# A change to a kernel

A Trainium2 kernel in raw Bass. Each change is traced through the code before it is run; then its result is given, and at the end why.

## The inputs

From the reference program:

~~~python
D_MODEL = 1024
BATCH = 1
SEQ = 256
DEPTH = 2
F32 = jnp.float32
RMS_EPS = 1e-6
NEG = -1e30
N_ATTN_HEADS = 8
ATTN_HEAD_DIM = 64
ATTN_WIDTH = N_ATTN_HEADS * ATTN_HEAD_DIM
REL_BUCKETS = 32
REL_MAX_DIST = 1024
SSD_HEADS = 24
SSD_HEAD_DIM = 64
SSD_INNER = SSD_HEADS * SSD_HEAD_DIM
SSD_GROUPS = 4
SSD_STATE = 128
SSD_CONV = 4
SSD_CHUNK = 128
SSD_XBC = SSD_INNER + 2 * SSD_GROUPS * SSD_STATE
SWA_KV_HEADS = 2
SWA_WINDOW = 128
SWA_BLOCK = 128
GDN_HEADS = 12
GDN_HEAD_DIM = 128
GDN_INNER = GDN_HEADS * GDN_HEAD_DIM
GDN_CONV = 4
GDN_CHUNK = 64
MOBA_BLOCK = 256
MOBA_TOPK = 3
MOBA_QBLOCK = 128
FFN_DIM = 2816
FFN_CONV = 3
MIX_WIDTH = SSD_INNER + ATTN_WIDTH
AB_SIZES = (SSD_INNER, SSD_XBC, SSD_HEADS, ATTN_WIDTH, SWA_KV_HEADS * ATTN_HEAD_DIM, SWA_KV_HEADS * ATTN_HEAD_DIM)
AB_COLS = sum(AB_SIZES)
AB_SPLITS = tuple(int(v) for v in np.cumsum(AB_SIZES)[:-1])
CD_COLS = sum(CD_SIZES)
CD_SPLITS = tuple(int(v) for v in np.cumsum(CD_SIZES)[:-1])
~~~

The reference program's inputs, by name, type and shape:

~~~text
x: float32 [1, 256, 1024]
c: float32 [1, 1024]
rel_bias: float32 [32, 8]
norm_w: float32 [2, 4, 1024]
ada_w: float32 [2, 1024, 6144]
ada_b: float32 [2, 6144]
ab_w_in: float32 [1, 1024, 4888]
ab_w_out: float32 [1, 2048, 1024]
ssd_conv_w: float32 [1, 4, 2560]
ssd_conv_b: float32 [1, 2560]
ssd_dt_bias: float32 [1, 24]
ssd_a_log: float32 [1, 24]
ssd_d: float32 [1, 24]
ssd_norm_w: float32 [1, 1536]
swa_sinks: float32 [1, 8]
cd_w_in: float32 [1, 1024, 7704]
cd_w_out: float32 [1, 2048, 1024]
gdn_conv_w: float32 [1, 4, 4608]
gdn_dt_bias: float32 [1, 12]
gdn_a_log: float32 [1, 12]
gdn_norm_w: float32 [1, 128]
ffn_w_up: float32 [2, 1024, 5632]
ffn_conv_w: float32 [2, 3, 5632]
ffn_conv_b: float32 [2, 5632]
ffn_w_down: float32 [2, 2816, 1024]
~~~

## The kernel

This version passes the check below. Parts that the changes do not touch are left out, as marked.

~~~python
from contextlib import ExitStack
import numpy as np
import concourse.bass as bass
from concourse import mybir
F32 = mybir.dt.float32
F32R = mybir.dt.float32r
ACT = mybir.ActivationFunctionType
ALU = mybir.AluOpType
AX = mybir.AxisListType
ds = bass.ds
P = 128
D_MODEL, SEQ = 1024, 256
# ... lines 13 to 21 left out
XBC_T, ZT, GQ_T, MIX_T = 20, 12, 36, 16
def layout():
    parts, n = {}, 0
    for name, count in (("dt0", 1), ("conv0", XBC_T), ("q0", 4), ("k0", 1), ("v0", 1), ("z0", ZT), ("out0", MIX_T),
                        ("up0", 2 * FT), ("down0", FT), ("dt1", 1), ("conv1", GQ_T), ("q1", 4), ("k1", 4), ("v1", 4),
                        ("z1", ZT), ("out1", MIX_T), ("up1", 2 * FT), ("down1", FT)):
# ... lines 28 to 51 left out
def constants():
# ... lines 53 to 64 left out
    for lv in range(LEVELS):
        b = 1 << lv
        m = (s // (2 * b) == t // (2 * b)) & (s // b % 2 == 0) & (t // b % 2 == 1)
        c[:, CST["level"] + lv * GC:CST["level"] + (lv + 1) * GC] = m
# ... lines 69 to 83 left out
def build(nc, w_dram, ada_dram, x_dram, prm_dram, row_dram, cst_dram, bucket_dram, rel_dram, scratch, out_dram):
    with ExitStack() as ctx:
# ... lines 86 to 127 left out
        zs = sb("zs", [P, ZT, SEQ], at=arena + 36 * KB)
# ... lines 129 to 158 left out
        y_ssd = sb("y_ssd", [P, ZT, SEQ], at=at_lo)
        y_sq = sb("y_sq", [P, 2, 3, SEQ], at=arena + 64 * KB)
        y_mix = sb("y_mix", [P, ZT, SEQ], at=arena)
# ... lines 162 to 225 left out
        g_decay_mm, g_diff, g_decay, g_gram_mm, g_gram = (
            sem(n) for n in ("gdn_decay_mm", "gdn_diff", "gdn_decay", "gdn_gram_mm", "gdn_gram"))
        i_off, i_y_mm, i_y, i_y_bd, i_z_mm, i_zt_mm, i_inv, i_bd = (
# ... lines 229 to 245 left out
        def bank_id(n):
            name = next(q for q, (n0, cnt) in PARTS.items() if n0 <= n < n0 + cnt)
            if name == "z1":
# ... lines 249 to 251 left out
        before = {n: max((m for m in freed if m < n and bank_id(m) == bank_id(n)), default=None) for n in freed}
# ... lines 253 to 285 left out
        last_copy = {q: freed[PARTS[q][0] + PARTS[q][1] - 1][1] for q in ("k0", "v0", "z0", "k1", "v1", "z1")}
# ... lines 287 to 324 left out
            def stream(n0, end):
                if end - n0 >= 4:
                    with sp.Fori(0, (end - n0) // 4) as i:
                        for j in range(4):
                            load_w(n0 + j, i)
                for n in range(n0 + (end - n0) // 4 * 4, end):
                    load_w(n)
# ... lines 332 to 422 left out
        def _(pe):
# ... lines 424 to 464 left out
            def project(name, some=None, done=0):
                n0 = PARTS[name][0]
                def step(k, i, j):
                    if isinstance(k, int) and k < done:
                        return
                    n = n0 + j
                    if before[n] is not None:
                        s, at, per = freed[before[n]]
                        pe.wait_ge(s, 4 * per * i + at)
                    for a in range(2):
                        pe.wait_ge(w_split, 8 * i + 2 * n + a + 1)
                        hi, lo, _ = w_half(n, a)
                        for q in range(4):
                            t = 4 * a + q
                            for p_, (u, v) in enumerate(((hi, h_hi), (hi, h_lo), (lo, h_hi))):
                                last = mm(banks[n][:, 0:SEQ], u[:, q], v[:, t], t == 0 and p_ == 0, t == 7 and p_ == 2)
                        last.then_inc(w_used, 1)
                    if name[:-1] == "conv" and isinstance(k, int) and k == 1:
                        turn_dt(int(name[-1]))
                    ada_with(name, k)
                if some is None:
                    units(pe, name, step)
                else:
                    for k in some:
                        step(k, 0, k)
            def project_values(some):
                n0, cnt = PARTS["v1"]
                for k in some:
# ... lines 493 to 559 left out
            def attention(layer):
# ... lines 561 to 578 left out
                if layer == 0:
                    project("z0", some=(0,))
                    for m in range(3):
                        ada_unit(22 + 2 * m, PB[3])
                        ada_unit(23 + 2 * m, PB[3])
                        if m < 2:
                            project("z0", some=(m + 1,))
# ... lines 586 to 631 left out
            def ssd():
# ... lines 633 to 655 left out
                project("z0", some=(3,))
# ... lines 657 to 662 left out
                for n in range(12):
                    b, h0 = n // 6, 4 * (n % 6)
                    if n >= 2:
                        pe.wait_ge(d_decay, n - 1)
                    for q in range(4):
                        col = S("da", 24 * b + h0 + q, 1)
                        last = mm(AB[n % 2][:, q * P:q * P + P], bc(col, P, P), C("triu"))
                    last.then_inc(d_decay_mm, 1)
                    if n < 8:
                        project("z0", some=(4 + n,))
                    for m in ((24 + n,) if n in (6, 7) else (16 + 2 * n, 17 + 2 * n) if n >= 8 else ()):
                        ada_unit(m, PB[3])
                    if n:
                        ssd_outputs(n - 1)
                ssd_outputs(11)
                for g in range(SSD_G):
                    pe.wait_ge(d_sq, g + 1)
                    for k in range(3):
                        last = column_sums(AB[0], y_sq[:, g % 2, k], 2 * g, g == 0 and k == 0, g == 3 and k == 2)
                    last.then_inc(d_sum, 1)
                pe.wait_ge(d_inv, 1)
                for g in range(SSD_G):
                    last = spread_rows(PB[g // 2][:, (g % 2) * SEQ:(g % 2 + 1) * SEQ], S("group_inv", 2 * g, 2))
                    if g % 2:
                        last.then_inc(d_spread, 1)
            def stacks(out, a, b, m):
                for q in range(8):
                    for j in range(2):
                        last = mm(out[j * GC:j * GC + GC, q * GC:q * GC + GC], a(8 * m + q)[:, j * GC:j * GC + GC], b(8 * m + q))
                return last
            def lengths(n):
                pe.wait_ge(n_sq, n + 1)
                for q in range(2):
                    last = column_sums(PB[2], g_sq[:, n % 3, q], 4 * n + 2 * q, n == 0 and q == 0, n == 11 and q == 1)
                last.then_inc(n_sum, 1)
            def unit_lengths():
                pe.wait_ge(n_inv, 1)
                pe.wait_ge(bias_ready, 2)
                for n in range(12):
                    if n >= 4:
                        pe.wait_ge(n_unit, n - 3)
                    for q in range(2):
                        last = spread_rows(AB[n % 4][:, q * SEQ:q * SEQ + SEQ], S("l2_inv", 4 * n + 2 * q, 2))
                    last.then_inc(n_spread, 1)
                pe.wait_ge(gate_ready, 2)
                either = [bc(C("same_chunk", j * GC, 1), P, P) for j in range(2)]
                for q, summed in enumerate([C("triu_chunk"), C("same_chunk")] + either):
                    last = mm(PB[2][:, 24 * q:24 * q + 24], summed, S("da", 0, 24))
                last.then_inc(g_cum_mm, 1)
                pe.wait_ge(n_unit, 12)
            def gdn():
                pe.wait_ge(g_cum, 1)
                for n in range(6):
                    if n >= 2:
                        pe.wait_ge(g_decay, n - 1)
                    for q in range(4):
                        last = mm(PB[n % 2][:, q * P:q * P + P], bc(S("da", 4 * n + q, 1), P, P), C("triu_chunk"))
                    last.then_inc(g_decay_mm, 1)
                pe.wait_ge(n_unit, 12)
                for n in range(6):
                    if n >= 4:
                        pe.wait_ge(k_copied, n - 3)
                    for q in range(4):
                        b, h = (4 * n + q) // GH, (4 * n + q) % GH
                        last = pe.transpose(AB[n % 4][:, q * P:q * P + P], conv1[:, 12 + h, b * P:b * P + P], C("ident"))
                    last.then_inc(k_turned, 1)
                pe.wait_ge(k_copied, 6)
                for m in range(3):
                    for w, rhs in ((0, 12), (1, 0)):
                        bank = 2 * m + w
                        if bank >= 4:
                            pe.wait_ge(g_gram, bank - 3)
                        for q in range(8):
                            b, h = (8 * m + q) // GH, (8 * m + q) % GH
                            for j in range(2):
                                t = slice(b * P + j * GC, b * P + j * GC + GC)
                                last = mm(AB[bank % 4][j * GC:j * GC + GC, q * GC:q * GC + GC], conv1[:, 12 + h, t],
                                          conv1[:, rhs + h, t])
                        last.then_inc(g_gram_mm, 1)
                of, iv, it = (lambda s: off_bd[:, s]), (lambda s: inv[:, s]), (lambda s: inv_t[:, s])
                it_bd, sy, sy_bd = (lambda s: inv_t_bd[:, s]), (lambda s: step_y[:, s]), (lambda s: step_y_bd[:, s])
# ... lines 744 to 760 stand in the diff
                            stacks(BANKS[3 + m], it_bd, sy, m).then_inc(i_z_mm, 1)
                        pe.wait_ge(i_y_bd, at)
                        stacks(BANKS[m], sy_bd, it, m).then_inc(i_zt_mm, 1)
                pe.wait_ge(i_inv, 3 * LEVELS)
                pe.wait_ge(g_scaled, 4)
                def ks(n):
                    c, g = SCAN[n]
                    if not c:
                        return
                    pe.wait_ge(c_state, 3 * (c - 1) + g + 1)
                    if n >= 4:
                        pe.wait_ge(c_resid, n)
                    for q in range(4):
                        h = 4 * g + q
                        last = mm(BANKS[0][(c % 2) * GC:(c % 2) * GC + GC, q * GD:q * GD + GD],
                                  conv1[:, 12 + h, c * GC:c * GC + GC], state[:, h])
                    last.then_inc(c_ks_mm, 1)
                def tr(n):
                    c, g = SCAN[n]
                    b, r = c // 2, slice((c % 2) * GC, (c % 2) * GC + GC)
                    pe.wait_ge(c_resid, n + 1)
                    if n >= 2:
                        pe.wait_ge(c_vnew, n - 1)
                    for q in range(4):
                        h = 4 * g + q
                        last = mm(BANKS[2 + n % 2][r, q * GD:q * GD + GD], inv_t[:, b * GH + h], resid[:, c % 2, n % 2, q])
                    last.then_inc(c_tr_mm, 1)
                def ou(n):
                    c, g = SCAN[n]
                    b, r = c // 2, slice((c % 2) * GC, (c % 2) * GC + GC)
                    pe.wait_ge(c_vnew, n + 1)
                    if n >= 2:
                        pe.wait_ge(c_o, n - 1)
                    for q in range(4):
                        h = 4 * g + q
                        o = BANKS[4 + n % 2][r, q * GD:q * GD + GD]
                        if c:
                            mm(o, conv1[:, h, c * GC:c * GC + GC], state[:, h], True, False)
                        last = mm(o, attn_t[:, b * GH + h], v_new[:, c % 2, g, q], not c, True)
                    last.then_inc(c_o_mm, 1)
                    if c == 3:
                        return
                    if n >= 2:
                        pe.wait_ge(c_state, n - 1)
                    for q in range(4):
                        last = mm(BANKS[6 + n % 2][:, q * GD:q * GD + GD], k_tok[:, b, 4 * g + q], v_new[:, c % 2, g, q])
                    last.then_inc(c_u_mm, 1)
                for n in range(len(SCAN) + 2):
                    if n < len(SCAN):
                        ks(n)
                    if 0 <= n - 1 < len(SCAN):
                        tr(n - 1)
                    if n >= 2:
                        ou(n - 2)
                for n, (g, b) in enumerate(OUT_STEPS):
                    pe.wait_ge(o_scaled, n + 1)
                    if n >= 3:
                        pe.wait_ge(o_mixed, n - 2)
                    for q in range(4):
                        last = pe.transpose(PB[1 + n % 3][:, q * P:q * P + P], o_tok[:, b, 4 * g + q], C("ident"))
                    last.then_inc(o_turned, 1)
            pe.wait_ge(in_landed[0], 16)
            pe.wait_ge(in_landed[1], 16)
            for g in range(PRM_G):
                last = pe.transpose(PB[g // 4][:, (g % 4) * P:(g % 4 + 1) * P], prm_rows[:, g, :], C("ident"))
            last.then_inc(prm_turned, 1)
            pe.wait_ge(c_ready, 1)
            for m in range(16):
                if m not in ADA_SUMMED:
                    ada_unit(m, PB[3], first=m == 0)
                elif m % 2 == 0:
                    ada_sums(m, PB[3])
                if m == 9:
                    turn_x(0, 0, range(4))
                    turn_x(0, 1, range(4))
            pe.wait_ge(in_landed[4], 32)
            pe.wait_ge(rel_ones, 1)
            for v in range(2):
                last = mm(PB[1 + v][0:AH, 0:384], rel[0:33, :], bucket[0:33, v, :])
            last.then_inc(vec_mm, 1)
            pe.wait_ge(vec_copied, 1)
            project_first(PARTS["dt0"][0], 0)
            project("conv0")
            bias_tiles(0)
            pe.wait_ge(conv_taps, 3 * XBC_T)
            project("q0")
            project("k0")
            project("v0")
# ... lines 849 to 855 left out
            project("up0", done=1)
# ... lines 857 to 861 left out
            project("conv1")
            bias_tiles(1)
            pe.wait_ge(conv_taps, 3 * (XBC_T + GQ_T))
            for k in range(4):
                project("q1", some=(k,))
                lengths(2 * k)
                lengths(2 * k + 1)
            for k in range(4):
                project("k1", some=(k,))
# ... lines 871 to 881 left out
            project("up1", done=1)
            accumulate(3, g_ready, FT, lambda k: k)
        @block.scalar
        def _(act):
# ... lines 886 to 899 left out
            def stream(name, before=None, after=None, some=None):
                n0, cnt = PARTS[name]
                def step(k, i, j):
                    n = n0 + j
                    if name in POSTS:
                        if isinstance(k, int) and k == cnt - 1:
                            return
                        round_half(n + 2, 0, i)
                        round_half(n + 2, 1, i)
                        if isinstance(k, int) and k == (11 if cnt == MIX_T else 17):
                            gain_rows(POSTS.index(name))
                        return
                    round_half(n + 2, 0, i)
                    if before is not None:
                        act.wait_ge(w_used, 8 * i + 2 * n + 2)
                        act.nop(nofuse=True)
                        before(k, i, j, banks[n][:, 0:SEQ])
                    round_half(n + 2, 1, i)
                    if after is not None and j:
                        after(k - 1, i, j - 1)
                if some is None:
                    units(act, name, step)
                else:
                    for k in some:
                        step(k, 0, k)
                if after is not None:
                    after(cnt - 1, 0, cnt - 1)
# ... lines 927 to 1014 left out
            def attention(layer):
                n8 = AH * layer
                if layer:
                    stream("v1", some=(0, 1))
# ... lines 1019 to 1026 left out
                if layer == 0:
                    stream("z0", copy_z, some=(0, 1, 2))
                else:
                    stream("v1", some=(2, 3))
# ... lines 1031 to 1041 left out
                    act.activation(probs_t[:, h % 2], AB[h % 3][:, 0:384], ACT.Copy).then_inc(s_copied, 1)
                    if h % 2 == 1 and h >= 3:
                        attention_out(layer, h // 2 - 1)
                attention_out(layer, 3)
            def attention_out(layer, t):
                act.wait_ge(s_out, AH * layer + 2 * t + 2)
                act.activation(a_hi[:, 18 + t], O_BANK[t % 2][:, 0:SEQ], ACT.Copy).then_inc(s_rounded, 1)
            def gates(layer):
                n = 48 if layer == 0 else 24
                heads = (SSD_H, GH)[layer]
                act.wait_ge(gate_abs, layer + 1)
                act.activation(S("e", 0, n), S("abs", 0, n), ACT.Exp, scale=-1.0).then_inc(gate_exp, 1)
                act.activation(S("a", 0, heads), rows[:, ROW[f"a_log{layer}"]:ROW[f"a_log{layer}"] + heads], ACT.Exp).then_inc(gate_exp, 1)
                act.activation(S("be", 0, 24), S("bx", 0, 24), ACT.Exp, scale=-1.0).then_inc(gate_exp, 1)
                act.wait_ge(gate_ln, layer + 1)
                act.activation(S("ln", 0, n), S("u", 0, n), ACT.Ln).then_inc(gate_exp, 1)
            def copy_z(k, i, j, ps):
                act.activation(zs[:, k], ps, ACT.Copy).then_inc(copied, 1)
            def z_to_silu(k, i, j, ps):
                act.activation(zs[:, k], ps, ACT.Silu).then_inc(copied, 1)
            def silu_z():
                act.wait_ge(copied, last_copy["z0"])
                for g in range(4):
                    act.activation(zs[:, 3 * g:3 * g + 3], zs[:, 3 * g:3 * g + 3], ACT.Silu).then_inc(z_silu, 1)
            def ssd():
                flat = lambda ap: ap.rearrange("p a b -> p (a b)")
                def item(m, dst, width=512):
                    act.wait_ge(d_item_mm, m + 1)
                    act.activation(dst, AB[m % 4][:, 0:width], ACT.Copy).then_inc(d_item, 1)
                gates(0)
                for m in range(6):
                    item(m, xs_tok[:, m // 3, 512 * (m % 3):512 * (m % 3) + 512])
                item(6, flat(b_tok[:, :, :]))
                for b in range(NB):
                    item(7 + b, flat(cb[:, b]))
                act.wait_ge(d_cum, 1)
                act.activation(S("tail", 0, 24), S("tail", 0, 24), ACT.Exp).then_inc(d_tail, 1)
                stream("z0", copy_z, some=(3,))
                for g in range(SSD_G):
                    item(9 + g, h_in[:, 384 * g:384 * g + 384], 384)
                for n in range(12):
                    act.wait_ge(d_diff, n + 1)
                    if n >= 6:
                        act.wait_ge(d_y_mm, n - 1)
                        act.activation(flat(cexp[:, n % 2]), AB[n % 2][:, :], ACT.Exp)
                    act.activation(flat(lmat[:, n % 2]), flat(lmat[:, n % 2]), ACT.Exp).then_inc(d_decay, 1)
                    if n < 8:
                        stream("z0", copy_z, some=(4 + n,))
                silu_z()
                for g in range(SSD_G):
                    act.wait_ge(d_gated, g + 1)
                    if g >= 2:
                        act.wait_ge(d_sum, g - 1)
                    act.activation(y_sq[:, g % 2], y_ssd[:, 3 * g:3 * g + 3], ACT.Square).then_inc(d_sq, 1)
                act.wait_ge(d_sum, SSD_G)
                act.activation(S("group_rms", 0, 8), AB[0][:, 0:8], ACT.Sqrt, bias=EPS, scale=1.0 / 384).then_inc(d_root, 1)
                act.wait_ge(ada_added, 40)
                for g in range(SSD_G):
                    act.wait_ge(d_mix, g + 1)
                    act.activation(a_hi[:, 3 * g:3 * g + 3], y_mix[:, 3 * g:3 * g + 3], ACT.Copy).then_inc(d_rounded, 1)
            def square(n):
                if n >= 3:
                    act.wait_ge(n_sum, n - 2)
                act.activation(g_sq[:, n % 3], conv1[:, 2 * n:2 * n + 2], ACT.Square).then_inc(n_sq, 1)
            def lengths():
                gates(1)
                act.wait_ge(g_cum, 1)
                act.activation(S("tail", 0, 24), S("tail", 0, 24), ACT.Exp).then_inc(g_tail, 1)
                for j in range(2):
                    act.activation(S(f"tot{j}", 0, 24), S(f"tot{j}", 0, 24), ACT.Exp).then_inc(g_tot, 1)
            def gdn():
                flat = lambda ap: ap.rearrange("p a b -> p (a b)")
                for n in range(6):
                    act.wait_ge(g_diff, n + 1)
                    act.activation(flat(egc[:, 4 * n:4 * n + 4]), PB[n % 2][:, :], ACT.Exp)
                    d_ = flat(dec[:, 4 * n:4 * n + 4])
                    act.activation(d_, d_, ACT.Exp).then_inc(g_decay, 1)
                halves = (slice(0, GC), slice(GC, P))
                def transposed_bd(at, m):
                    act.wait_ge(i_inv, at)
# ... lines 1122 to 1127 stand in the diff
                for lv in range(1, LEVELS):
                    for m in range(3):
                        s8 = slice(8 * m, 8 * m + 8)
                        act.wait_ge(i_y_mm, 3 * lv + m + 1)
                        if lv < LEVELS - 1:
                            act.activation(flat(step_y[:, s8]), BANKS[m][:, :], ACT.Copy).then_inc(i_y, 1)
                        if lv == 1 and m == 0:
                            act.wait_ge(zeroed, 3)
# ... lines 1136 to 1143 stand in the diff
                for n, (c, g) in enumerate(SCAN):
                    b, r = c // 2, slice((c % 2) * GC, (c % 2) * GC + GC)
                    act.wait_ge(c_o_mm, n + 1)
                    for q in range(4):
                        act.activation(o_sq[r, b, 4 * g + q], BANKS[4 + n % 2][r, q * GD:q * GD + GD], ACT.Square,
                                       accum_out=S("o_rms", b * GH + 4 * g + q, 1, r.start, r.stop)).then_inc(o_sqd, 1)
                    act.activation(o_tok[r, b, 4 * g:4 * g + 4], BANKS[4 + n % 2][r, :].rearrange("p (a d) -> p a d", a=4),
                                   ACT.Copy).then_inc(c_o, 1)
                act.wait_ge(o_sqd, 48)
                act.activation(S("o_rms", 0, 24), S("o_rms", 0, 24), ACT.Sqrt, bias=EPS, scale=1.0 / GD).then_inc(o_root, 1)
                for n, (g, b) in enumerate(OUT_STEPS):
                    act.wait_ge(o_mixed, n + 1)
                    act.activation(a_hi[:, 4 * g:4 * g + 4, b * P:b * P + P], o_t[:, n % 3], ACT.Copy).then_inc(o_rounded, 1)
            def key0(k, i, j, ps):
                for kv in range(2):
                    for half in range(2):
                        last = act.activation(att_k[half * AD:half * AD + AD, kv], ps[kv * AD:kv * AD + AD], ACT.Copy)
                last.then_inc(copied, 1)
            def values(k, i, j, ps):
                act.activation(v_rows[:, :], ps, ACT.Copy).then_inc(v0_copied, 1)
            def turned_values():
                act.wait_ge(v0_turned, 1)
                act.activation(att_v[:, :, 0:P], banks[PARTS["v0"][0]][:, SEQ:2 * SEQ].rearrange("p (b c) -> p b c", b=NB),
                               ACT.Copy).then_inc(copied, 1)
            def mixer(layer):
                stream(f"dt{layer}", lambda k, i, j, ps: act.activation(dt_rows[:, :], ps, ACT.Copy).then_inc(dt_copied, 1))
                conv(layer)
                for q in range(4):
                    if q == 0:
                        act.wait_ge(hankel_mm, layer + 1)
                        if layer == 0:
                            act.wait_ge(bias_vec_stored, 16)
                    last = act.activation(bias[:, 2 * q:2 * q + 2].rearrange("p a b -> p (a b)"), AB[q][:, :], ACT.Copy)
                last.then_inc(bias_ready, 1)
                query = lambda k, i, j, ps: act.activation(att_q[:, j], ps, ACT.Copy, scale=AD ** -0.5).then_inc(copied, 1)
                if layer == 0:
                    stream("q0", query)
                    stream("k0", key0)
                else:
                    act.wait_ge(conv_done, XBC_T + GQ_T)
                    square(0)
                    square(1)
                    square(2)
                    for k in range(8):
                        if k < 4:
                            stream("q1", query, some=(k,))
                        else:
                            stream("k1", copy_unit(ACT.Copy, lambda k: att_k[:, k]), some=(k - 4,))
                        for n in (2 * k + 3, 2 * k + 4):
                            if n < 12:
                                square(n)
                        if k == 6:
                            act.wait_ge(n_sum, 12)
                            act.activation(S("l2", 0, 48), PB[2][:, 0:48], ACT.Sqrt, bias=EPS).then_inc(n_root, 1)
                    lengths()
                if layer == 0:
                    stream("v0", values)
                    turned_values()
                attention(layer)
                (ssd, gdn)[layer]()
                stream(f"out{layer}")
            act.wait_ge(prm_ready, 1)
            act.wait_ge(c_zeroed, 1)
            act.activation(c_cols[:, :], prm[:, PRM["c"]:PRM["c"] + 8], ACT.Silu)
            act.activation(c_silu[:, :, C_COL], prm[:, PRM["c"]:PRM["c"] + 8], ACT.Silu).then_inc(c_ready, 1)
            pre_norm(0, PARTS["dt0"][0])
            mixer(0)
            post_norm(0)
            pre_norm(1, PARTS["up0"][0])
            up(0)
            stream("down0")
            post_norm(1)
            pre_norm(2, PARTS["dt1"][0])
            mixer(1)
            post_norm(2)
            pre_norm(3, PARTS["up1"][0])
            up(1)
            stream("down1")
            post_norm(3)
        @block.vector
        def _(dve):
# ... lines 1225 to 1249 left out
            def stream(name, work=None, after=None, some=None):
                n0, cnt = PARTS[name]
                def step(k, i, j):
                    n = n0 + j
                    halves = [lambda a=a: split_half(n + 2, a, i) for a in range(2)]
                    if name in POSTS and isinstance(k, int) and k == cnt - 1:
                        late_gains(name)
                        return
                    if name in ADA_WITH and not k_tail(name, k):
                        m, t = ADA_WITH[name] + j // 2 * 2 - 2 * (name[:-1] == "out"), 4 * (j % 2)
                        ada_term(m, t, i)
                        halves.pop(0)()
                        ada_term(m, t + 1, i)
                        halves.pop(0)()
                        ada_term(m, t + 2, i)
                        ada_term(m, t + 3, i)
                    if work is not None:
                        work(k, i, j, banks[n][:, 0:SEQ], halves)
                    for half in halves:
                        half()
                    if name == "down1" and isinstance(k, int) and k == 3:
                        read_mods(92, 96, PB[2])
                        make_gain(1, 3, 7)
                    if after is not None and j:
                        after(k - 1, i, j - 1)
                if some is None:
                    units(dve, name, step)
                else:
                    for k in some:
                        step(k, 0, k)
                if after is not None:
                    after(cnt - 1, 0, cnt - 1)
# ... lines 1282 to 1411 left out
            def attention(layer):
                n8 = AH * layer
                if layer:
                    stream("v1", some=(0, 1))
# ... lines 1416 to 1429 left out
                if layer == 0:
                    stream("z0", some=(0, 1, 2))
                else:
                    stream("v1", some=(2, 3))
# ... lines 1434 to 1464 left out
            def ssd():
# ... lines 1466 to 1479 left out
                stream("z0", some=(3,))
# ... lines 1481 to 1508 left out
                for n in range(12):
                    if n < 8:
                        stream("z0", some=(4 + n,))
                    if n < 11:
                        diff(n + 1)
                    weights(n)
                    if n:
                        outputs(n - 1)
                outputs(11)
                dve.wait_ge(d_y, 12)
                for g in range(SSD_G):
                    t = slice(3 * g, 3 * g + 3)
                    dve.wait_ge(z_silu, g + 1)
                    dve.tensor_tensor(y_ssd[:, t], y_ssd[:, t], zs[:, t], ALU.mult).then_inc(d_gated, 1)
                dve.wait_ge(d_root, 1)
                dve.reciprocal(S("group_inv", 0, 8), S("group_rms", 0, 8)).then_inc(d_inv, 1)
                for g in range(SSD_G):
                    dve.wait_ge(d_spread, g // 2 + 1)
                    for k in range(3 * g, 3 * g + 3):
                        last = dve.scalar_tensor_tensor(y_mix[:, k], y_ssd[:, k], prm[:, PRM["ssd_norm"] + k:PRM["ssd_norm"] + k + 1],
                                                        PB[g // 2][:, (g % 2) * SEQ:(g % 2 + 1) * SEQ], ALU.mult, ALU.mult)
                    last.then_inc(d_mix, 1)
                    if g:
                        mix_rest(g - 1)
                mix_rest(3)
                mark_attention(0)
            def mix_rest(g):
                dve.wait_ge(d_rounded, g + 1)
                for k in range(3 * g, 3 * g + 3):
                    dve.tensor_tensor(a_lo[:, k], y_mix[:, k], a_hi[:, k].bitcast(F32), ALU.subtract).then_inc(mix_ready, 1)
            def mark_attention(layer):
                dve.wait_ge(mix_ready, MIX_T * layer + 12)
                dve.sem_inc(mix_ready, 4)
            def lengths():
                gates(1)
                for n in range(12):
                    dve.wait_ge(n_spread, n + 1)
                    t = conv1[:, 2 * n:2 * n + 2]
                    dve.tensor_tensor(t, t, AB[n % 4][:, :].rearrange("p (a t) -> p a t", a=2), ALU.mult).then_inc(n_unit, 1)
                dve.wait_ge(g_cum_mm, 1)
                link(dve.tensor_copy(S("cum", 0, 24), PB[2][:, 0:24]))
                for j in range(2):
                    dve.tensor_copy(S(f"tot{j}", 0, 24), PB[2][:, 48 + 24 * j:72 + 24 * j])
                dve.tensor_tensor(S("tail", 0, 24), PB[2][:, 24:48], S("cum", 0, 24), ALU.subtract).then_inc(g_cum, 1)
            def gdn():
                stack = lambda ap, n: bc(ap.rearrange("p (s d) -> p s d", d=1), ap.shape[0], ap.shape[1], n)
                keep = bc(C("keep_chunk", 0, GC).rearrange("p (a d) -> p a d", a=1), P, 4, GC)
                for n in range(6):
                    dve.wait_ge(g_decay_mm, n + 1)
                    ps = PB[n % 2][:, :].rearrange("p (a d) -> p a d", a=4)
                    for j in range(2):
                        r = slice(j * GC, j * GC + GC)
                        last = dve.tensor_tensor(dec[r, 4 * n:4 * n + 4], ps[r, :, r], stack(S("cum", 4 * n, 4, r.start, r.stop), GC), ALU.subtract)
                    link(last)
                    dve.tensor_tensor(dec[:, 4 * n:4 * n + 4], dec[:, 4 * n:4 * n + 4], keep, ALU.min).then_inc(g_diff, 1)
                dve.wait_ge(g_tail, 1)
                for n in range(6):
                    dve.wait_ge(k_turned, n + 1)
                    b, h = 4 * n // GH, 4 * n % GH
                    dve.tensor_tensor(k_tok[:, b, h:h + 4], AB[n % 4][:, :].rearrange("p (a d) -> p a d", a=4),
                                      stack(S("tail", 4 * n, 4), GD), ALU.mult).then_inc(k_copied, 1)
                ident = bc(C("ident_chunk", 0, GC).rearrange("p (a d) -> p a d", a=1), P, 8, GC)
                three = lambda bank: bank[:, :].rearrange("p (a d) -> p a d", a=8)
                def off_blocks(lv, m):
                    s8 = slice(8 * m, 8 * m + 8)
                    for r in (slice(0, GC), slice(GC, P)):
                        mask = bc(C("level", lv * GC, GC, r.start, r.stop).rearrange("p (a d) -> p a d", a=1), GC, 8, GC)
                        last = dve.tensor_tensor(off_bd[r, s8, r], sys_t[r, s8], mask, ALU.mult)
                    last.then_inc(i_off, 1)
                for m in range(3):
                    s8 = slice(8 * m, 8 * m + 8)
                    dve.wait_ge(g_gram_mm, 2 * m + 1)
                    dve.wait_ge(g_decay, min(6, 2 * m + 2))
                    link(dve.tensor_tensor(sys_t[:, s8], three(AB[2 * m % 4]), dec[:, s8], ALU.mult))
                    link(dve.tensor_tensor(sys_t[:, s8], sys_t[:, s8], stack(S("beta", 8 * m, 8), GC), ALU.mult))
                    dve.sem_inc(g_gram, 1)
                    dve.wait_ge(g_gram_mm, 2 * m + 2)
                    dve.tensor_tensor(attn_t[:, s8], three(AB[(2 * m + 1) % 4]), dec[:, s8], ALU.mult).then_inc(g_gram, 1)
                    if m == 0:
                        dve.wait_ge(zeroed, 2)
                    off_blocks(0, m)
# ... lines 1590 to 1599 stand in the diff
                            s8 = slice(8 * m, 8 * m + 8)
                            dve.wait_ge(i_y_mm, m + 1)
                            dve.tensor_tensor(inv[:, s8], ident, three(BANKS[m]), ALU.subtract).then_inc(i_inv, 1)
                    if lv < LEVELS - 1:
                        for m in range(3):
                            dve.wait_ge(i_y_mm, 3 * lv + m + 1)
                            off_blocks(lv + 1, m)
                    if lv:
                        for m in range(3):
                            s8 = slice(8 * m, 8 * m + 8)
                            dve.wait_ge(i_inv, 3 * (lv - 1) + m + 1)
                            if lv < LEVELS - 1:
                                dve.wait_ge(i_z_mm, 3 * (lv - 1) + m + 1)
# ... lines 1613 to 1620 stand in the diff
                    if c == 0:
                        if n >= 2:
                            dve.wait_ge(c_tr_mm, n - 1)
                        dve.tensor_copy(resid[r, 0, n % 2], v_tok[r, b, 4 * g:4 * g + 4]).then_inc(c_resid, 1)
                    else:
                        dve.wait_ge(c_ks_mm, n - 2)
                        dve.tensor_tensor(resid[r, c % 2, n % 2], v_tok[r, b, 4 * g:4 * g + 4],
                                          BANKS[0][r, :].rearrange("p (a d) -> p a d", a=4), ALU.subtract).then_inc(c_resid, 1)
                def values(n):
                    c, g = SCAN[n]
                    b, r = c // 2, slice((c % 2) * GC, (c % 2) * GC + GC)
                    dve.wait_ge(c_tr_mm, n + 1)
                    dve.tensor_tensor(v_new[r, c % 2, g], BANKS[2 + n % 2][r, :].rearrange("p (a d) -> p a d", a=4),
                                      stack(S("beta", b * GH + 4 * g, 4, r.start, r.stop), GD), ALU.mult).then_inc(c_vnew, 1)
                def states(n):
                    c, g = SCAN[n]
                    if c == 3:
                        return
                    b, j = c // 2, c % 2
                    dve.wait_ge(c_u_mm, n + 1)
                    if c == 0:
                        dve.tensor_copy(state[:, 4 * g:4 * g + 4], BANKS[6 + n % 2][:, :].rearrange("p (a d) -> p a d", a=4)).then_inc(c_state, 1)
                        return
                    for q in range(4):
                        h = 4 * g + q
                        last = dve.scalar_tensor_tensor(state[:, h], state[:, h], S(f"tot{j}", b * GH + h, 1),
                                                        BANKS[6 + n % 2][:, q * GD:q * GD + GD], ALU.mult, ALU.add)
                    last.then_inc(c_state, 1)
                dve.wait_ge(g_tot, 2)
                dve.wait_ge(zeroed, 5)
                for n in range(len(SCAN) + 2):
                    if n < len(SCAN):
                        residual(n)
                    if 0 <= n - 1 < len(SCAN):
                        values(n - 1)
                    if n >= 2:
                        states(n - 2)
                def o_rest(n):
                    g, b = OUT_STEPS[n]
                    dve.wait_ge(o_rounded, n + 1)
                    t = slice(b * P, b * P + P)
                    dve.tensor_tensor(a_lo[:, 4 * g:4 * g + 4, t], o_t[:, n % 3], a_hi[:, 4 * g:4 * g + 4, t].bitcast(F32),
                                      ALU.subtract).then_inc(o_split, 1)
                    if b:
                        dve.wait_ge(o_split, n + 1)
                        dve.sem_inc(mix_ready, 4)
                def scale(n):
                    g, b = OUT_STEPS[n]
                    o = o_tok[:, b, 4 * g:4 * g + 4]
                    dve.tensor_tensor(o, o, stack(S("o_inv", b * GH + 4 * g, 4), GD), ALU.mult).then_inc(o_scaled, 1)
                dve.wait_ge(o_root, 1)
                link(dve.reciprocal(S("o_inv", 0, 24), S("o_rms", 0, 24)))
                dve.wait_ge(c_o, 12)
                dve.wait_ge(copied, last_copy["z1"])
                scale(0)
                scale(1)
                for n, (g, b) in enumerate(OUT_STEPS):
                    if n + 2 < len(OUT_STEPS):
                        scale(n + 2)
                    dve.wait_ge(o_turned, n + 1)
                    if n >= 3:
                        dve.wait_ge(o_split, n - 2)
                    dve.scalar_tensor_tensor(o_t[:, n % 3], PB[1 + n % 3][:, :].rearrange("p (a t) -> p a t", a=4),
                                             prm[:, PRM["gdn_norm"]:PRM["gdn_norm"] + 1],
                                             zs[:, 4 * g:4 * g + 4, b * P:b * P + P], ALU.mult, ALU.mult).then_inc(o_mixed, 1)
                    if n:
                        o_rest(n - 1)
                o_rest(5)
                mark_attention(1)
            def mixer(layer):
                stream(f"dt{layer}")
                conv(layer)
                dve.wait_ge(dt_read, layer + 1)
                stream(f"q{layer}")
                if layer:
                    stream("k1", some=(0, 1, 2))
                    dve.wait_ge(n_root, 1)
                    link(dve.reciprocal(S("l2_inv", 0, 48), S("l2", 0, 48)))
                    dve.tensor_scalar(S("l2_inv", 0, 24), S("l2_inv", 0, 24), GD ** -0.5, None, ALU.mult).then_inc(n_inv, 1)
                    stream("k1", some=(3,))
# ... lines 1701 to 1754 left out
        def _(pool):
# ... lines 1756 to 1767 left out
            pool.wait_ge(i_off, 3 * LEVELS)
# ... lines 1769 to 1777 left out
def kernel(**inputs):
# ... lines 1779 to 1791 left out
    w_stream = np.ascontiguousarray(np.concatenate(
        mixer_units(ab, ZT, XBC_T, 6, 4096, 0, 1536, 4120, None) + [unit_rows(v["ab_w_out"][0])] + ffn_units(0)
        + mixer_units(cd, ZT, GQ_T, 8, 6144, 4608, 0, 6168, 7192) + [unit_rows(v["cd_w_out"][0])] + ffn_units(1), axis=1))
# ... lines 1795 to 1814 left out
~~~

## The check

Each version is built for the chip and then run in the instruction-level simulator with its race detector on. The run must end, and the outputs must be finite and agree with the reference within bounds. A version can fail by a data race, a semaphore race, a deadlock, NaN or inf, wrong values, a read of memory that it has not written, or a refusal by the build. The simulator fills memory that was never written with NaN and refuses most reads of bytes that still belong to an earlier tile. The race detector takes semaphore waits and drains, with what follows from them, as order. Queue order serves between TensorE's matmuls and transposes, except in the row-tile case below; on another engine it does not order a compute instruction's write after an earlier compute instruction's read, whatever the distance. It also counts as data races, when nothing orders them, two engines on one PSUM bank and 32-partition quadrant, reads included; two matmuls from different row tiles of one tiling mode into one bank and quadrant; and two Pool instructions in which different Q7 cores both read or both write the same 16 partitions, the cores being counted from each operand's start partition. A wait on an engine's compute instruction covers its earlier compute instructions. Most reads of SBUF or PSUM bytes last written under another tensor's name are refused, padding included.

## Change 1, to the kernel above

~~~diff
--- before.py
+++ after.py
@@ -744,17 +744,21 @@
                 pe.wait_ge(g_decay, 6)
                 for lv in range(LEVELS):
                     for m in range(3):
-                        pe.wait_ge(i_off, 3 * lv + m + 1)
                         if lv:
+                            pe.wait_ge(i_off, 3 * lv + m + 1)
                             pe.wait_ge(i_inv, 3 * (lv - 1) + m + 1)
+                        else:
+                            pe.wait_ge(g_gram, 3)
+                            project("z1", some=((0, 1), (2,), (3,))[m])
+                            pe.wait_ge(i_off, m + 1)
                         stacks(BANKS[m], of, iv if lv else (lambda s: C("ident_chunk", 0, GC)), m).then_inc(i_y_mm, 1)
                     if not lv:
                         pe.wait_ge(g_gram, 6)
                         continue
                     for m in range(3):
                         at = 3 * (lv - 1) + m + 1
-                        if at <= ZT:
-                            project("z1", some=(at - 1,))
+                        if at + 4 <= ZT:
+                            project("z1", some=(at + 3,))
                         if lv < LEVELS - 1:
                             pe.wait_ge(i_y, at)
                             pe.wait_ge(i_bd, at)
@@ -1122,6 +1126,7 @@
                     for r in halves:
                         last = act.activation(inv_t_bd[r, 8 * m:8 * m + 8, r], inv_t[r, 8 * m:8 * m + 8], ACT.Copy)
                     last.then_inc(i_bd, 1)
+                stream("z1", z_to_silu, some=range(4))
                 act.wait_ge(zeroed, 2)
                 for m in range(3):
                     transposed_bd(m + 1, m)
@@ -1136,8 +1141,8 @@
                         for r in halves:
                             last = act.activation(step_y_bd[r, s8, r], BANKS[m][r, :].rearrange("p (a d) -> p a d", a=8), ACT.Copy)
                         last.then_inc(i_y_bd, 1)
-                        if 3 * (lv - 1) + m < ZT:
-                            stream("z1", z_to_silu, some=(3 * (lv - 1) + m,))
+                        if 3 * (lv - 1) + m + 4 < ZT:
+                            stream("z1", z_to_silu, some=(3 * (lv - 1) + m + 4,))
                     if lv < LEVELS - 2:
                         for m in range(3):
                             transposed_bd(3 * lv + m + 1, m)
@@ -1590,10 +1595,13 @@
                     mask = bc(C("level", 0, GC).rearrange("p (a d) -> p a d", a=1), P, 8, GC)
                     link(dve.tensor_tensor(inv_t[:, s8], sys_t[:, s8], mask, ALU.mult))
                     dve.tensor_tensor(inv_t[:, s8], ident, inv_t[:, s8], ALU.subtract)
+                    if m:
+                        stream("z1", some=(m - 1,))
                 dve.wait_ge(g_gram_mm, 6)
                 for b in range(NB):
                     t = conv1[:, 12:12 + GH, b * P:b * P + P]
                     dve.tensor_tensor(t, t, egc[:, b * GH:b * GH + GH], ALU.mult).then_inc(g_scaled, 1)
+                stream("z1", some=(2, 3))
                 for lv in range(LEVELS):
                     if lv == 0:
                         for m in range(3):
@@ -1613,8 +1621,8 @@
                                 dve.tensor_tensor(inv[:, s8], inv[:, s8], three(BANKS[3 + m]), ALU.subtract)
                             dve.wait_ge(i_zt_mm, 3 * (lv - 1) + m + 1)
                             dve.tensor_tensor(inv_t[:, s8], inv_t[:, s8], three(BANKS[m]), ALU.subtract).then_inc(i_inv, 1)
-                            if 3 * (lv - 1) + m < ZT:
-                                stream("z1", some=(3 * (lv - 1) + m,))
+                            if 3 * (lv - 1) + m + 4 < ZT:
+                                stream("z1", some=(3 * (lv - 1) + m + 4,))
                 def residual(n):
                     c, g = SCAN[n]
                     b, r = c // 2, slice((c % 2) * GC, (c % 2) * GC + GC)
~~~

### Trace

1. Hunks in order.
 - PE, level loop: at lv 0, `pe.wait_ge(g_gram, 3)` and `project("z1", some=((0, 1), (2,), (3,))[m])` now precede the `i_off` wait. At lv >= 1 the unit index becomes `at + 3`, for `at` up to 8. Touches the z1 banks, `w_split`, `w_used`, `g_gram`, `i_off`.
 - ACT: `stream("z1", z_to_silu, some=range(4))` before `transposed_bd`. Touches `zs[:, 0:4]`, `copied`, the rounded weights.
 - ACT, level loop: unit index plus 4.
 - DVE, gram loop: `stream("z1", some=(m - 1,))` at m = 1 and 2, then `stream("z1", some=(2, 3))` after the `g_scaled` multiplies. Touches the weight splits.
 - DVE, level loop: unit index plus 4.

2. Is every unit run once on each engine? PE: 0, 1, 2, 3 at lv 0, then `at` = 1..8 gives 4..11. ACT: 0..3, then 3(lv-1)+m+4 gives 4..11. DVE: 0, 1, then 2, 3, then 4..11. Twelve each, in ascending order, so the totals on `copied`, `w_used` and `w_split` stay the same. `last_copy["z1"]` keeps its value. Closed.

3. Can the first units deadlock? ACT and DVE round and split unit n + 2 during unit n (`round_half(n + 2, 0, i)`, `split_half(n + 2, a, i)`). Units 0 and 1 of z1 were therefore split during v1 units 2 and 3, and PE can project unit 0 with no z1 stream run.
 PE's `g_gram` 3 comes from DVE's `dve.sem_inc(g_gram, 1)` at m = 1, which precedes DVE's first z1 stream. DVE unit 0 needs both rounded halves of unit 2. ACT gives the second after `w_used` shows unit 0 done, and PE gets there at `g_gram` 3. DVE unit 1, at m = 2, needs the second half of unit 3 and so PE's unit 1. PE issues that right after unit 0, before its `i_off` 1 wait.

4. PE at m = 1 projects unit 2, whose split is DVE unit 0. PE at m = 2 projects unit 3, whose split is DVE unit 1. DVE units 2 and 3 split 4 and 5, and need PE units 2 and 3 done. For those PE waits on `i_off` 1 and 2, already incremented at m = 0 and 1. All six gram groups (`g_gram_mm` 6) were issued earlier on PE, so DVE's waits at m = 2 are met. ACT waits on `i_inv` only after its four units, and no i_inv is needed for them. No cycle.

5. Middle and last trips. At lv 1, m 0, PE projects unit 4, split by DVE unit 2. Unit 6 at `at` = 3 needs DVE unit 4, which follows `i_zt_mm` 1, issued by PE at `at` = 1. The distance of two holds throughout. At `at` = 8 (lv 3, m 1) unit 11 goes; on ACT and DVE it splits ahead for `out1`, now earlier, touching weights only. At lv 5 no z1 call remains. Closed, apart from the unprinted ring helpers.

6. Are the matmul banks free when z1 comes early? Which physical banks are `BANKS`? In the code before the change, `stacks(BANKS[0], ...)` ran after only `i_off` 1, while gram bank 4, in AB[0], was not yet read by DVE. `BANKS[0]` is thus not AB[0]. The `pe.wait_ge(g_gram, 6)` before levels that use `BANKS[3 + m]` fits an order of PB first, then AB: BANKS[4..7] = AB[0..3]. The levels use BANKS[0..5], which leaves BANKS[6] and [7], that is AB[2] and AB[3], for z1. The return lines of `bank_id` for z1 are left out, so this is an inference.

7. Does `g_gram` 3 free them? Gram bank 2 (AB[2]) is read by the `sys_t` multiply of m = 1, followed by the third increment. Gram bank 3 (AB[3]) is read by `attn_t[:, s8], three(AB[(2 * m + 1) % 4])` at m = 1, whose increment is the fourth. Three increments therefore free AB[2], but not AB[3]. PE then projects units 0 and 1 back to back.
 If the two units alternate between the spare banks, one of them writes AB[3] while DVE may still be reading it. The `before[n]` wait looks only at `freed` entries for streamed units; nothing printed puts the gram product among them. The Trainium skill's PSUM page says a TensorE write and a VectorE read on one bank and quadrant at once is a collision. If z1 has AB[2] alone, 3 is exactly enough, and unit 1 waits for unit 0's copy. This stays open.

8. The later stacks: `BANKS[0]` and `BANKS[1]` (PB) were last read for decay, and `BANKS[2]` for the attention outputs. `pe.wait_ge(g_decay, 6)` covers both. `i_off` m + 1 is still waited on before each stack. Closed.

9. Does the early `zs` write hit live bytes? `zs` sits at `arena + 36 * KB`, 12 KB long; units 0..3 fill its first 4 KB. Formerly ACT wrote unit 0 at lv 1 after `i_y_mm` 4. That count needs `i_inv` 1, which DVE raises after its `g_scaled` multiplies. So every DVE read of `egc` (`dve.tensor_tensor(t, t, egc[:, b * GH:b * GH + GH], ALU.mult)`) was ordered before the first `zs` write.

10. Now ACT writes `zs` after its last decay Exp, waiting for `w_used` of the unit. For unit 0 that carries `g_gram` 3, well before the `egc` reads. Any tensor sharing 36..40 KB and read by DVE up to `g_scaled` would lose its order. `egc` is 24 x 128 fp32, 12 KB, the same size as `zs`, and dead just before the old first write. Its address is among the lines left out, so the overlap cannot be shown. The projection's inputs `h_hi` and `h_lo` stayed live to unit 11 before, so reading them earlier is safe.

11. Are operands legal? Each moved call is the same instruction on the same kind of operand. `z_to_silu` reads PSUM on ACT and writes fp32 SBUF. The DVE splits are unchanged. No new shape or allocation appears, so the build has nothing new to refuse.

12. Weighing. Counts, unit order and the wait graph close, so a hang or wrong totals are unlikely. Two orders were lost with the move and are not visibly replaced. The first is `g_gram` 3 where AB[3] needs 4, with two units projected at once. The second is the `zs` write that now precedes `g_scaled`. Either would show as a data race, the PSUM one met first. Both depend on unprinted placement (one spare bank, or `zs` clear of `egc`), so a pass remains possible. The forecast is a data race, on the bank of gram product 3 or on the early `zs` bytes.

Verdict before the run: it fails with a data race (chance of passing: 42 in 100).

### Result

The version passed the check. It also gave the right result on a Trainium2 chip.

## Why change 1 passed

A near version deadlocked:

~~~text
DeadlockException: Deadlock detected!
simulate(): machine quiescent with 9 timeline(s) still parked — deadlock:
  Core 0: DVE waits for ACT, ACT waits for PE, PE waits for DVE.
  The program has branches, so an instruction said to be still to come may never run.
  Core 0: DVE is stuck at I-11130 (TensorTensor, kernel.py:1242): w_rounded (Sem120) is 344 and must be >= 345. ACT I-8083 (Activation, kernel.py:903) would add 1, but ACT is stuck at it; 111 more instructions would add to it.
[cut]
~~~

From that version to this one:

~~~diff
--- before.py
+++ after.py
@@ -1596,10 +1596,11 @@
                     link(dve.tensor_tensor(inv_t[:, s8], sys_t[:, s8], mask, ALU.mult))
                     dve.tensor_tensor(inv_t[:, s8], ident, inv_t[:, s8], ALU.subtract)
-                    stream("z1", some=(m,))
+                    if m:
+                        stream("z1", some=(m - 1,))
                 dve.wait_ge(g_gram_mm, 6)
                 for b in range(NB):
                     t = conv1[:, 12:12 + GH, b * P:b * P + P]
                     dve.tensor_tensor(t, t, egc[:, b * GH:b * GH + GH], ALU.mult).then_inc(g_scaled, 1)
-                stream("z1", some=(3,))
+                stream("z1", some=(2, 3))
                 for lv in range(LEVELS):
                     if lv == 0:
~~~

The most fragile place is the first z1 split on DVE. PE may not project z1 unit 0 before `pe.wait_ge(g_gram, 3)`, and DVE adds the third increment only at m = 1, after the `sys_t` multiplies. The near version ran `stream("z1", some=(m,))` at m = 0, when DVE had added only two. That call splits unit 2 of z1, whose rounded halves ACT must first supply.

Assuming FT = 2816/128 = 22 and one increment per half, z1 starts at unit 170. A `w_rounded` of 344 then covers units 0 to 171, and 345 is the first half of unit 172. DVE waits for that half, ACT is stuck at the Activation that would add it, and ACT waits for PE. PE's own wait is likely `g_gram` 3, since the message names only the engines; DVE cannot add the third while parked. That is the printed cycle.

`if m:` with `some=(m - 1,)` holds DVE unit 0 until m = 1 is past its `g_gram` increments. PE then runs units 0 and 1 before its `i_off` 1 wait, so unit 1 at m = 2 is served too. The rule comes from the printed waits and the message. On PSUM, 3 frees AB[2] but not AB[3]; the detector's pass shows no unordered bank pair in its run, and the chip run is separate evidence.

The trace in hindsight. Step 12 went wrong. It turned two open placement questions, from steps 7 and 10, into the forecast. Step 7 had found that with AB[2] alone "3 is exactly enough", yet the alternation between two banks was only assumed. Step 10 took `egc` and `zs` as possible sharers because both are 12 KB and one dies as the other starts. Equal size is not an address, so no printed line established either race. The printed code did give the wait graph, which steps 3 to 5 had closed, and the count 3 that matches the last reader of AB[2]. The passing run reports neither race.

Step 3 reached the right order but was loose on the halves. It says ACT gives "the second after `w_used` shows unit 0 done". By the unit count, the message points to the first half of unit 2 being held as well. That does not change its conclusion, because PE can start unit 0 at `g_gram` 3, which DVE adds before its first z1 call. Step 3 never asked what one trip earlier would do, which is where the near version failed.

To carry over. When a look-ahead weight stream is moved between engines' other work, check that each split call comes after the same engine's increment that releases the matmuls whose buffers the split needs. A suspected overlap that no printed address supports should stay a doubt and not become the forecast.
